# A change to a kernel

A Trainium2 kernel in raw Bass. Each change is traced through the code before it is run; then its result is given, and at the end why.

## The inputs

From the reference program:

~~~python
D_MODEL = 1024
BATCH = 1
SEQ = 1024
DEPTH = 1
GRID_W = 64
CTX_LEN = 256
N_MOD = 6
DIFF_HEADS = 4
DIFF_DH = 64
DIFF_VD = 2 * DIFF_DH
ATTN_WIDTH = DIFF_HEADS * DIFF_VD
HY_WIDTH = D_MODEL - ATTN_WIDTH
HY_ORDER = 2
HY_DIRS = 2
HY_EMB_DIM = 33
HY_BANDS = (HY_EMB_DIM - 1) // 2
HY_FILTER_ORDER = 64
HY_DECAY_TARGET = 1e-2
HY_FAST_DECAY_PCT = 0.3
HY_SLOW_DECAY_PCT = 1.5
Q_COLS = DIFF_HEADS * 2 * DIFF_DH
K_COLS = Q_COLS
V_COLS = ATTN_WIDTH
HY_COLS = (HY_ORDER + 1) * HY_WIDTH
IN_COLS = Q_COLS + K_COLS + V_COLS + HY_COLS
MIX_WIDTH = ATTN_WIDTH + HY_WIDTH
D_FF = 2816
SHORT_CONV = 3
ROPE_BASE = 10000.0
QBLOCK = 128
EPS = 1e-6
F32 = jnp.float32
CHUNK = 64
LEFT_CHUNKS = 8
HEAD_DIM = 64
N_HEADS_A = 8
N_HEADS_B = 8
WIDTH_A = N_HEADS_A * HEAD_DIM
WIDTH_B = N_HEADS_B * HEAD_DIM
MAX_REL = 128
N_REL = 2 * MAX_REL + 1
QUERY_BLOCK = 128
CONV_WIDTH = 3
IN_WIDTH = 3 * WIDTH_A + 3 * WIDTH_B + 2 * D_MODEL
_drawn_inputs = setup_inputs
def setup_inputs(seed=0):
    out = dict(first_inputs(seed))
    for name, value in second_inputs(seed + 1).items():
        if name != "x":
            out[name + "_2"] = value
    return out
def setup_inputs(seed=0):
    import zlib
    import numpy as np
    out = dict(_drawn_inputs(seed))
    spreads = {}
    factors = {'b_mod': 3.11,
     'norm_mix': 8.0,
     'norm_ffn': 8.0,
     'lam_q1': 8.0,
     'lam_k1': 8.0,
     'lam_q2': 5.138,
     'lam_k2': 22.221,
     'subln': 8.0,
     'hy_conv_b': 5.324,
     'hy_freq': 8.0,
     'hy_norm': 8.0,
     'ffn_conv_b': 8.0,
     'norm1_g_2': 5.795,
     'q_norm_g_2': 8.0,
     'k_norm_g_2': 8.0,
     'rel_bias_2': 6.343,
     'norm2_g_2': 3.804,
     'ffn_conv_b_2': 7.855}
    for name, (base, spread) in spreads.items():
        noise = np.random.default_rng([zlib.crc32(name.encode()), seed]).standard_normal(out[name].shape)
        drawn = base * np.exp(spread * noise) if base else spread * noise
        out[name] = __import__('jax').numpy.asarray(drawn.astype(out[name].dtype))
    for name, factor in factors.items():
        out[name] = (out[name] * factor).astype(out[name].dtype)
    return out
~~~

## The kernel

This version passes the check below. Parts that the changes do not touch are left out, as marked.

~~~python
from contextlib import ExitStack
import math
import numpy as np
import concourse.bass as bass
from concourse import mybir
F32 = mybir.dt.float32
F32R = mybir.dt.float32r
ALU = mybir.AluOpType
ACT = mybir.ActivationFunctionType
AX = mybir.AxisListType
DFF = 2816
NF = DFF // 128
EPS = 1e-6
# ... lines 14 to 66 left out
class Signal:
    def __init__(self, sem, by=1):
        self.sem, self.by, self.count, self.final, self.value = sem, by, 0, 0, {}
    def mark(self, *key):
        self.count += self.by
        assert self.final or key not in self.value, key
        assert not self.final or self.value[key] == self.count, key
        self.value[key] = self.count
        return self.sem, self.by
    def at(self, *key):
        assert not self.final or key in self.value, key
        return self.sem, self.value.get(key, self.by)
    def last(self):
        return self.sem, max(self.final, self.by)
# ... lines 81 to 83 left out
    def then_inc(self, *a):
        return self
# ... lines 86 to 92 left out
    def wait_ge(self, sem, value):
        if self.seen.get(id(sem), 0) < value:
            self.seen[id(sem)] = value
            self.x.wait_ge(sem, value)
# ... lines 97 to 124 left out
def after(e, *signals):
    for s in signals:
        e.wait_ge(*s.last())
# ... lines 128 to 153 left out
def load_weights(k, e, upto):
    while k.next_load < min(upto + 1, len(k.sched)):
        j = k.next_load
        name, i, kind = k.sched[j]
        if j >= N_RAW:
# ... lines 159 to 164 left out
            elif before == "first":
                e.wait_ge(*k.sums.at(b + 1, "s4"))
                if (b + 1, "m2") in k.pieces.index:
                    e.wait_ge(*k.low.at(b + 1, "m2"))
            else:
                e.wait_ge(*k.low.at(b, "m4"))
        e.dma_start(k.RAW[:, j % N_RAW, :], k.A["w_" + name][i]).then_inc(*k.raw[j % N_RAW].mark(j))
# ... lines 172 to 174 left out
    before = j - 2 if k.sched[j - 2][2] in PRODUCTS else None
# ... lines 176 to 203 left out
def split_high(k, e, upto, done=None):
    if done is None:
        done = k.pieces.last_of.get(upto - 3, -1)
    last = k.pieces.last_of[min(upto, len(k.sched) - 1)]
# ... lines 208 to 218 left out
def split_low(k, e, upto, done=None):
    if done is None:
        done = k.pieces.last_of.get(upto - 2, -1)
    last = k.pieces.last_of[min(upto, len(k.sched) - 1)]
# ... lines 223 to 261 left out
def blk(i, n=128):
    return slice(i * n, (i + 1) * n)
# ... lines 264 to 272 left out
def pe_start(k, e):
    s, PS, H = k.start, k.PS, k.H
    P = k.pairs_start
    free = {b: [] for b in range(8)}
    def claim(b):
        for x in free[b]:
            e.wait_ge(*x)
# ... lines 280 to 282 left out
    for i in range(3):
        b = P["mlp", i]
        if i == 0:
            e.wait_ge(*k.in_mlp.last())
# ... lines 287 to 291 left out
        free[b] = [s.dve.at("arg", i, 0)]
# ... lines 293 to 302 left out
    for o in range(2):
        for mt in range(8):
            b = P["w", o, mt]
            e.wait_ge(*s.act.at("sin", 2))
            e.wait_ge(*k.in_filter.last())
# ... lines 308 to 342 left out
def act_start(k, e):
    s, PS, H = k.start, k.PS, k.H
    P = k.pairs_start
    e.wait_ge(*k.in_small.last())
    e.activation(k.sg[:, :], k.small[:, SOFF["c"]:SOFF["c"] + 16], ACT.Silu).then_inc(*s.act.mark("silu"))
    e.wait_ge(*s.pe.at("lam"))
    e.activation(k.lamb[:, 0:2], PS[:, 6, 0:2], ACT.Exp).then_inc(*s.act.mark("lam"))
# ... lines 350 to 354 left out
    for o in range(2):
        for mt in range(8):
            q = mt % 2
            e.wait_ge(*k.in_filter.last())
# ... lines 359 to 364 left out
            e.activation(k.win[:, q, :], k.dl[:, blk(o, 1024)], ACT.Exp, scale=k.fcol[:, mt:mt + 1]).then_inc(*s.act.mark("win", o, mt))
# ... lines 366 to 411 left out
def dve_start(k, e):
    s, PS, H = k.start, k.PS, k.H
# ... lines 414 to 418 left out
    e.wait_ge(*k.in_small.last())
    for i in range(2):
        e.tensor_tensor(k.lt[:, i:i + 1], k.sm(f"lam_q{i + 1}", 0, 64), k.sm(f"lam_k{i + 1}", 0, 64), ALU.mult).then_inc(*s.dve.mark("lam_qk", i))
    lamb = k.lamb
    e.wait_ge(*s.act.at("lam"))
    e.tensor_tensor(lamb[:, 2:3], lamb[:, 1:2], lamb[:, 0:1], ALU.subtract).then_inc(*s.dve.mark("lam", 0))
    e.wait_ge(*s.dve.at("lam", 0))
    e.tensor_scalar(lamb[:, 3:4], lamb[:, 2:3], LAM_INIT, None, ALU.subtract).then_inc(*s.dve.mark("lam", 1))
    e.tensor_scalar(lamb[:, 4:5], k.sm("subln"), 1.0 - LAM_INIT, None, ALU.mult).then_inc(*s.dve.mark("subln"))
    e.memset(k.w23[:, :], 0.0).then_inc(*s.dve.mark("w23"))
    a0, a1 = k.mlp_arg, k.mlp_turn
    for i in range(3):
        e.wait_ge(*s.pe.at("mlp", i))
        e.tensor_scalar(a0, PS[:, P["mlp", i], :], k.sm(f"hy_b{i + 1}"), k.sm("hy_freq"), ALU.add, ALU.mult).then_inc(*s.dve.mark("arg", i, 0))
# ... lines 433 to 447 left out
    for o in range(2):
        for mt in range(8):
# ... lines 450 to 465 left out
        for i in range(8):
            split_low(k, e, unit + 2)
            unit += 1
            if o == 1 and i == 0:
                for h in range(2):
                    rx = k.Rx[:, blk(h, 512)]
                    e.wait_ge(*s.pe.at("rx", h))
                    e.tensor_scalar(rx, PS[:, P["rx",] + h, :], 1.0 / 1024, EPS, ALU.mult, ALU.add).then_inc(*s.dve.mark("rx", h))
# ... lines 474 to 476 left out
                e.tensor_scalar(k.Rc[:, :], PS[:, P["rc",], 0:256], 1.0 / 1024, EPS, ALU.mult, ALU.add).then_inc(*s.dve.mark("rc"))
# ... lines 478 to 502 left out
        for mt in range(8):
# ... lines 504 to 530 left out
def sp_start(k, e):
    s, A = k.start, k.A
    e.dma_start(k.small[:, :], A["small"][:, :]).then_inc(*k.in_small.mark(0))
    e.dma_start(k.ident[:, :], A["ident"][:, :]).then_inc(*k.in_small.mark(1))
    e.dma_start(k.zf[:, :], A["zf"][:, :]).then_inc(*k.in_mlp.mark(0))
    e.dma_start(k.w1[:, :], A["hy_w1"][:, :]).then_inc(*k.in_mlp.mark(1))
    e.wait_ge(*s.dve.at("w23"))
    for a in range(2):
        for b in range(2):
            at = slice(64 * b, 64 * b + 64)
            e.dma_start(k.w23[at, 128 * a + 64 * b:128 * a + 64 * b + 64], A[f"hy_w{a + 2}"][:, :]).then_inc(*k.in_mlp.mark(2 + 2 * a + b))
    e.dma_start(k.fcol[:, :], A["fcol"][:, :]).then_inc(*k.in_filter.mark(0))
    e.dma_start(k.w4[0:64, :], A["hy_w4"][:, :]).then_inc(*k.in_filter.mark(1))
    e.dma_start(k.w4[64:128, :], A["hy_w4"][:, :]).then_inc(*k.in_filter.mark(2))
    e.dma_start(k.dl[:, :], A["deltas"][:, :]).then_inc(*k.in_filter.mark(3))
    load_weights(k, e, 3)
    e.dma_start(k.xc0, A["ctxT"].rearrange("k p n -> p k n")).then_inc(*k.in_ctx.mark(0))
    for i in range(8):
        e.dma_start(k.X[:, i, :], A["xT"][i]).then_inc(*k.in_x[i].mark(0))
# ... lines 550 to 567 left out
    before = k.slots_qkv[key][1]
# ... lines 569 to 574 left out
def pe_qkv(k, e, free):
    s, PS, H, Hc = k.qkv, k.PS, k.H, k.Hc
    P = k.pairs_qkv
    def claim(b):
        for x in free[b]:
            e.wait_ge(*x)
# ... lines 581 to 595 left out
    free[6] = [k.start.act.at("lam")]
    free[7] = [k.start.dve.at("modc")]
# ... lines 598 to 622 left out
    free[0], free[1] = [s.dve.at("vc")], [s.act.at("vc")]
    def rope(n):
        sl = k.slots_qkv["rope", n, 0][0]
        e.wait_ge(*k.in_rope.last())
# ... lines 627 to 639 left out
        free[b] = free[b + 1] = [s.act.at("rope", n)]
# ... lines 641 to 661 left out
        free[b] = free[b + 1] = [s.dve.at("hy", n, 1)]
# ... lines 663 to 667 left out
    free[7] = [s.dve.at("modx")]
    return free
def act_qkv(k, e):
    s, PS, H, Hc = k.qkv, k.PS, k.H, k.Hc
# ... lines 672 to 695 left out
    for n in range(8):
# ... lines 697 to 701 left out
        e.activation(k.ev[:, sl, :], k.two(P["qk", n]), ACT.Copy, scale=0.125 if n < 4 else 1.0).then_inc(*s.act.mark("rope", n))
# ... lines 703 to 705 left out
    for n in range(12):
# ... lines 707 to 711 left out
        e.activation(o, k.two(P["hy", n]), ACT.Identity, bias=k.small[:, cb + n:cb + n + 1], scale=k.small[:, cw + 12 + n:cw + 13 + n]).then_inc(*s.act.mark("hy", n))
# ... lines 713 to 715 left out
def dve_qkv(k, e):
    s, PS, H, Hc = k.qkv, k.PS, k.H, k.Hc
# ... lines 718 to 772 left out
    def rope(n):
        a, b = k.slots_qkv["rope", n, 0][0], k.slots_qkv["rope", n, 1][0]
        e.wait_ge(*k.in_rope.last())
# ... lines 776 to 825 left out
def pool_qkv(k, e):
    s = k.qkv
    def store(key, dst, src):
        sl = k.slots_qkv[key][0]
        before = k.slots_qkv[key][1]
        if before and not (before[0] == "rope" and before[2] == 1):
            e.wait_ge(*k.st_ev[sl].at(*before))
        e.dma_start(dst, src).then_inc(*k.st_ev[sl].mark(*key))
# ... lines 834 to 844 left out
    def rope(n):
        a, b = k.slots_qkv["rope", n, 0][0], k.slots_qkv["rope", n, 1][0]
        e.wait_ge(*k.in_rope.last())
# ... lines 848 to 871 left out
def sp_qkv(k, e):
    load_weights(k, e, 37)
    after(e, *k.start.every(), *k.st_ko)
    e.dma_start(k.xc, k.A["ctxT"].rearrange("k p n -> p k n")).then_inc(*k.in_ctx.mark(1))
    e.dma_start(k.rope[:, :, :], k.A["rope"][:, :, :]).then_inc(*k.in_rope.mark(0))
    e.dma_start(k.perm[:, :], k.A["perm"][:, :]).then_inc(*k.in_rope.mark(1))
# ... lines 878 to 883 left out
def pe_att1(k, e, free):
    s, PS = k.att1, k.PS
    def claim(b):
        for x in free[b]:
            e.wait_ge(*x)
# ... lines 889 to 906 left out
        free[6] = [(s.dve if c else s.act).at("turn", j, c)]
# ... lines 908 to 949 left out
def act_att1(k, e):
    s, PS, H = k.att1, k.PS, k.H
    st, E, O, sq = k.st1, k.E1, k.O1t, k.sq1
# ... lines 953 to 968 left out
    def leave(g):
# ... lines 970 to 976 left out
        e.activation(sq[:, g % 2, :], p, ACT.Square).then_inc(*s.act.mark("sq", g))
    def norms(g):
# ... lines 979 to 981 left out
        if g:
            if g >= 3:
                e.wait_ge(*s.pool.at("o", g - 3))
            e.activation(k.Rb1[:, (g - 1) % 2, :], PS[:, 7, 0:256], ACT.Copy, scale=k.lamb[:, 4:5]).then_inc(*s.act.mark("r", g - 1))
# ... lines 986 to 1002 left out
def dve_att1(k, e):
    s, PS = k.att1, k.PS
# ... lines 1005 to 1013 left out
    def combine(j):
# ... lines 1015 to 1017 left out
        e.reciprocal(st[:, sj, 3:4], st[:, sj, 2:3]).then_inc(*s.dve.mark("inv", j))
        e.wait_ge(*s.dve.at("inv", j))
        e.scalar_tensor_tensor(st[:, sj, 4:5], fac[:, 2, j:j + 1], st[:, sj, 3:4], k.lamb[:, 3:4], ALU.mult, ALU.mult).then_inc(*s.dve.mark("lam", j))
# ... lines 1021 to 1029 left out
    def squares_of(g):
        at = blk(g, 2)
        e.scalar_tensor_tensor(fac[:, 3, at], fac[:, 2, at], EPS, fac[:, 2, at], ALU.mult, ALU.mult).then_inc(*s.dve.mark("eps", g))
# ... lines 1033 to 1066 left out
def pe_hyena(k, e, free):
    s, PS, H, QR = k.hyena, k.PS, k.H, k.QR
    def claim(b):
        for x in free[b]:
            e.wait_ge(*x)
    for o in range(2):
# ... lines 1073 to 1093 left out
        for ft in range(8):
            j, uh, ul = take(k, e, "dinv", ft)
            e.wait_ge(*s.dve.at("q_lo", o, ft))
            for c in range(4):
# ... lines 1098 to 1102 left out
                if ft == 7:
                    x.then_inc(*s.pe.mark("inv", o, c))
# ... lines 1105 to 1112 left out
def act_hyena(k, e):
    s, PS, H, QR = k.hyena, k.PS, k.H, k.QR
    after(e, *k.att1.every())
    unit = k.unit_hyena
    for o in range(2):
        for b in range(8):
            pm, st = b // 4, b % 4
            if o:
                e.wait_ge(*s.pe.at("inv", 0, 3))
# ... lines 1122 to 1132 left out
    for c in range(4):
# ... lines 1134 to 1138 left out
        e.activation(k.tp[:, min(c, 1), :], k.z[:, c, :], ACT.Square).then_inc(*s.act.mark("sq", c))
# ... lines 1140 to 1147 left out
def dve_hyena(k, e):
    s, PS, H, QR = k.hyena, k.PS, k.H, k.QR
# ... lines 1150 to 1152 left out
    for o in range(2):
# ... lines 1154 to 1200 left out
        for c in range(4):
# ... lines 1202 to 1205 left out
            e.wait_ge(*s.pe.at("inv", o, c))
# ... lines 1207 to 1217 left out
    for c in range(1, 4):
        e.wait_ge(*s.act.at("sq", c))
# ... lines 1220 to 1222 left out
    for h in range(2):
        for c in range(5):
            if h == 0 and c in (0, 2):
# ... lines 1226 to 1229 left out
                e.tensor_scalar(r, PS[:, 6 + c // 2, :], 1.0 / 512, EPS, ALU.mult, ALU.add).then_inc(*s.dve.mark("norm", c // 2))
                e.wait_ge(*s.act.at("norm", c // 2))
                e.reciprocal(r, r).then_inc(*s.dve.mark("norm_inv", c // 2))
            if c < 4:
                y = z[:, c, blk(h, 512)]
                e.wait_ge(*s.dve.at("norm_inv", h))
                e.scalar_tensor_tensor(y, y, k.sm("hy_norm", c), kt[:, 0, blk(h, 512)], ALU.mult, ALU.mult).then_inc(*s.dve.mark("out", h, c))
# ... lines 1237 to 1315 left out
def pe_halves(k, e, O, free):
    s, PS, H = O.s, k.PS, k.H
    def claim(b):
        for x in free[b]:
            e.wait_ge(*x)
# ... lines 1321 to 1363 left out
def act_halves(k, e, O):
    s, H = O.s, k.H
    for t, (n, h) in enumerate(O.seq):
# ... lines 1367 to 1369 left out
        e.activation(k.acc2[:, h, :] if n == 0 else k.xt[:, t % 4, :], res(k, n, h), ACT.Square).then_inc(*s.act.mark("sq", t))
# ... lines 1371 to 1381 left out
    return e.activation(to, x, ACT.Identity, bias=O.shcol(i))
# ... lines 1383 to 1386 left out
def factor(k, e, O, h):
# ... lines 1388 to 1391 left out
    e.tensor_scalar(k.R2[:, :], k.PS[:, 6 + h, :], 1.0 / 1024, EPS, ALU.mult, ALU.add).then_inc(*s.dve.mark("norm", h))
    e.wait_ge(*s.act.at("norm", h))
    e.reciprocal(k.R2[:, :], k.R2[:, :]).then_inc(*s.dve.mark("norm_inv", h))
def scaled(k, e, O, i, h):
    s, x = O.s, res(k, i, h)
    e.wait_ge(*s.dve.at("norm_inv", h))
    e.wait_ge(*k.st_res[h].at(s, 7))
    e.scalar_tensor_tensor(x, x, O.gcol(i), k.R2[:, :], ALU.mult, ALU.mult).then_inc(*s.dve.mark("o", i, h))
def dve_halves(k, e, O):
    s, PS, H = O.s, k.PS, k.H
# ... lines 1402 to 1407 left out
    for t, (n, h) in enumerate(O.seq):
# ... lines 1409 to 1421 left out
        e.wait_ge(*s.act.at("sq", t))
        if n:
            a = k.acc2[:, h, :]
            e.wait_ge(*(s.dve.at("acc", h, n - 1) if n > 1 else s.act.at("sq", O.seq.index((0, h)))))
# ... lines 1426 to 1450 left out
def store_res(k, e, O, t):
    n, h = O.seq[t]
    e.wait_ge(*O.s.dve.at("x", t))
    e.dma_start(k.d_res[n][:, blk(h, 512)], res(k, n, h)).then_inc(*k.st_res[h].mark(O.s, n))
# ... lines 1455 to 1544 left out
    s, PS, O = F.s, k.PS, F.O
# ... lines 1546 to 1549 left out
        free[b] = [up_left(F, x, i)]
# ... lines 1551 to 1566 left out
    free = half_sum(k, e, O, free, 1)
# ... lines 1568 to 1581 left out
def act_up(k, e, F):
    s, PS, O = F.s, k.PS, F.O
# ... lines 1584 to 1589 left out
    def middle(i, ab):
# ... lines 1591 to 1603 left out
        e.activation(k.cv2[:, :] if ab else k.hid2[:, i % KEEP, :], k.rows[:, ab, :], ACT.Identity,
                     bias=k.small[:, cb + f:cb + f + 1], scale=w).then_inc(*s.act.mark("middle", i, ab))
# ... lines 1606 to 1656 left out
def dve_up(k, e, F):
    s, PS, O = F.s, k.PS, F.O
# ... lines 1659 to 1706 left out
    for i in range(NF):
# ... lines 1708 to 1710 left out
        e.wait_ge(*s.pe.at("m6", i))
# ... lines 1712 to 1714 left out
        e.tensor_tensor(u2, PS[:, up_bank("m6", i), :], s1, ALU.add).then_inc(*s.dve.mark("u2", i))
# ... lines 1716 to 1735 left out
        e.wait_ge(*s.pe.at("m2", i))
# ... lines 1737 to 1739 left out
        e.tensor_tensor(rows[:, 0, 0:512], PS[:, up_bank("m2", i), :], s1, ALU.add).then_inc(*s.dve.mark("c11", i))
# ... lines 1741 to 1745 left out
        e.wait_ge(*s.pe.at("m4", i))
        e.tensor_tensor(rows[:, 1, 0:512], PS[:, up_bank("m4", i), :], u2, ALU.add).then_inc(*s.dve.mark("c21", i))
# ... lines 1748 to 1787 left out
def pe_down(k, e, F, free):
    s, PS = F.s, k.PS
    held = []
    for n in range(2 * NF):
        hf, first, last = n // NF, n % NF == 0, n % NF == NF - 1
# ... lines 1793 to 1813 left out
        free[dt] = [s.dve.at("x", 1, d)]
# ... lines 1815 to 1830 left out
    s, PS, dt = F.s, k.PS, ORDER[d]
# ... lines 1832 to 1851 left out
def load_hidden(k, e, F, m):
    n = LOADED[m]
    f, h = DOWN[n % NF], n // NF
    e.wait_ge(*F.s.pe.at("m6", NF - 1))
# ... lines 1856 to 1859 left out
def mid_store(k, e, F, h):
    for d, dt in enumerate(ORDER):
        e.wait_ge(*F.s.dve.at("x", h, d))
        e.dma_start(k.d_res[dt][:, blk(h, 512)], res(k, dt, h)).then_inc(*k.st_res[h].mark(k.mid, d))
def pool_down(k, e, F):
# ... lines 1865 to 1867 left out
    for hf in range(2):
        for a in range(2):
            e.wait_ge(*s.pe.at("m4", NF - 1))
# ... lines 1871 to 1877 left out
    else:
# ... lines 1879 to 1882 left out
        e.wait_ge(*k.st_out.last())
def mid_slot(k, d, w):
    return k.mt[:, (2 * d + w) % 4, :]
def mid_squares(k, e, F, h, d):
    s, dt = k.mid, ORDER[d]
    e.wait_ge(*F.s.dve.at("x", h, d))
    for w in range(2):
# ... lines 1890 to 1896 left out
        e.activation(k.accs[:, w, :] if d == 0 else mid_slot(k, d, w), res(k, dt, h), ACT.Square,
                     scale=k.sm("final_norm", dt) if w else 1.0).then_inc(*s.act.mark("sq", h, d, w))
def mid_add(k, e, F, h, d):
    s = k.mid
    for w in range(2):
        e.wait_ge(*s.act.at("sq", h, d, w))
        e.wait_ge(*(s.dve.at("acc", h, d - 1, w) if d > 1 else s.act.at("sq", h, 0, w)))
        e.tensor_tensor(k.accs[:, w, :], k.accs[:, w, :], mid_slot(k, d, w), ALU.add).then_inc(*s.dve.mark("acc", h, d, w))
def mid_sum(k, e, F, free, h):
    s = k.mid
    for w in range(2):
# ... lines 1908 to 1911 left out
        e.matmul(k.PS[:, b, :], k.ones[:, :], k.accs[:, w, :], start=True, stop=True).then_inc(*s.pe.mark("sum", h, w))
        free[b] = [s.dve.at("fac", h, 2 if w else 1)]
# ... lines 1914 to 1918 left out
def mid_factor(k, e, F, h):
    s, PS, r, r1 = k.mid, k.PS, k.RR[:, 0, :], mid_r1(k, h)
# ... lines 1921 to 1923 left out
    e.tensor_scalar(r, PS[:, ORDER[0], :], EPS / 1024, EPS * EPS, ALU.mult, ALU.add).then_inc(*s.dve.mark("fac", h, 0))
    e.tensor_scalar(r1, PS[:, ORDER[0], :], 1.0 / 1024, EPS, ALU.mult, ALU.add).then_inc(*s.dve.mark("fac", h, 1))
# ... lines 1926 to 1928 left out
def mid_roots(k, e, h):
    s = k.mid
    e.wait_ge(*s.dve.at("fac", h, 2))
    e.activation(k.RR[:, 0, :], k.RR[:, 0, :], ACT.Sqrt).then_inc(*s.act.mark("r", h))
    e.wait_ge(*s.dve.at("fac", h, 1))
    e.activation(mid_r1(k, h), mid_r1(k, h), ACT.Sqrt).then_inc(*s.act.mark("r1", h))
def mid_inverse(k, e, h):
    e.wait_ge(*k.mid.act.at("r", h))
    e.reciprocal(k.RR[:, 0, :], k.RR[:, 0, :]).then_inc(*k.mid.dve.mark("r", h))
def mid_rows(k, e, i, h):
# ... lines 1939 to 1941 left out
    e.wait_ge(*k.st_res[h].at(s, 7))
    e.scalar_tensor_tensor(x, x, k.gsc[:, 24 + i:25 + i], k.RR[:, 0, :], ALU.mult, ALU.mult).then_inc(*s.dve.mark("o", i, h))
def mid_high(k, e, i, h):
    e.wait_ge(*k.mid.dve.at("o", i, h))
    e.activation(k.H[:, 0, i, blk(h, 512)], res(k, i, h), ACT.Copy).then_inc(*k.mid.act.mark("hi", i, h))
def mid_low(k, e, i, h):
    e.wait_ge(*k.mid.act.at("hi", i, h))
    e.tensor_tensor(k.H[:, 1, i, blk(h, 512)], res(k, i, h), k.H[:, 0, i, blk(h, 512)].bitcast(F32), ALU.subtract).then_inc(*k.mid.dve.mark("lo", i, h))
# ... lines 1950 to 1968 left out
def act_mid_sum(k, e, x, q):
    e.wait_ge(*k.mid.dve.at(x, q))
    if x == "t1":
        e.wait_ge(*k.proj2.pe.at("v", 1, 1, 3))
    e.activation(block(k, x, q)[0], mid_plain(k, x, q), ACT.Copy).then_inc(*k.mid.act.mark("hi", x, q))
def dve_mid_sum_low(k, e, x, q):
    s = k.mid
# ... lines 1976 to 1982 left out
def pe_values(k, e, F, h, free):
    s, PS, H = k.proj2, k.PS, k.H
    for vs in range(2):
        for u_ in range(4):
            j, uh, ul = take(k, e, "proj2", 32 + 4 * vs + u_)
            for i in range(4 * h, 4 * h + 4):
                b = v_bank(h, vs, i)
                for q in range(2):
                    kt = 2 * u_ + q
                    e.wait_ge(*k.mid.dve.at("lo", kt, h))
# ... lines 1993 to 2003 left out
def act_values(k, e, h, vs):
    s = k.proj2
    for i in (4 * h + 1, 4 * h + 3):
        ev2_free(k, e, ("v", vs, i // 2))
        e.wait_ge(*s.pe.at("v", h, vs, 3))
        e.activation(k.ev2[:, k.slots_proj2["v", vs, i // 2][0], 512:1024], k.PS[:, v_bank(h, vs, i), :], ACT.Copy).then_inc(*s.act.mark("v", vs, i))
def dve_values(k, e, h, vs):
    s = k.proj2
    for i in (4 * h, 4 * h + 2):
        ev2_free(k, e, ("v", vs, i // 2))
        e.wait_ge(*s.pe.at("v", h, vs, 3))
        e.tensor_copy(k.ev2[:, k.slots_proj2["v", vs, i // 2][0], 0:512], k.PS[:, v_bank(h, vs, i), :]).then_inc(*s.dve.mark("v", vs, i))
def pool_values(k, e, h):
    s = k.proj2
    for vs in range(2):
        for i in (4 * h, 4 * h + 2):
            e.wait_ge(*s.dve.at("v", vs, i))
            e.wait_ge(*s.act.at("v", vs, i + 1))
            store_ev2(k, e, ("v", vs, i // 2), k.d_v2[vs][i:i + 2].rearrange("t p n -> p t n"),
                      k.ev2[:, k.slots_proj2["v", vs, i // 2][0], :].rearrange("p (t n) -> p t n", t=2))
# ... lines 2024 to 2057 left out
def dve_mid(k, e, F):
    s = k.mid
# ... lines 2060 to 2115 left out
def dve_mid_inverses(k, e, h):
    s = k.mid
# ... lines 2118 to 2120 left out
P2 = [(0, 1), (8, 9), (2, 3), (10, 11), (4, 5), (12, 13), (6, 7), (14, 15)] + [(n, n + 1) for n in range(16, 32, 2)]
NP2 = len(P2)
def slots_proj2():
    order = [("v", vs, i) for h in range(2) for vs in range(2) for i in (2 * h, 2 * h + 1)]
    order += [("n", n) for pair in P2 for n in pair]
    return {key: (i % 6, order[i - 6] if i >= 6 else None) for i, key in enumerate(order)}
def ev2_free(k, e, key):
    before = k.slots_proj2[key][1]
# ... lines 2129 to 2131 left out
    sl, before = k.slots_proj2[key]
    if before is not None:
        e.wait_ge(*k.st_ev[sl].at("proj2", *before))
    e.dma_start(dst, src).then_inc(*k.st_ev[sl].mark("proj2", *key))
def rows_of(k, n):
# ... lines 2137 to 2142 stand in the diff
    return i % 2 if x == "m2" else {"m1": 5, "m6": 6, "m5": 7, "m7": 5, "m3": 6, "m4": 7}[x]
def p2_left(s, x, i):
    return s.act.at("s1", i) if x == "m1" else s.dve.at({"m6": "u2", "m5": "c22", "m7": "u3", "m2": "c11", "m3": "c12", "m4": "c21"}[x], i)
def pe_proj2(k, e, F, free):
    s, PS = k.proj2, k.PS
    def claim(b):
# ... lines 2149 to 2173 stand in the diff
        j = p2_unit(k, i)
        assert k.sched[j][0:2] == ("proj2", n1) and k.next_unit == j - 1
        k.next_unit += 2
        for x in PRODUCTS["full"]:
            w, f, b = take_part(k, e, j, x), FACTOR[x], p2_bank(x, i)
            claim(b)
            for q in range(4):
                e.wait_ge(*mid_block_ready(k, f, q))
                hi, lo = block(k, f, q)
                y = mm3(e, PS[:, b, :], w[0][:, blk(q)], w[1][:, blk(q)], hi, lo, q == 0, q == 3)
# ... lines 2184 to 2196 stand in the diff
    def by(i, x):
        split_high_by(k, e, (p2_unit(k, i), x))
    def finish(i):
        for a, n in enumerate(P2[i]):
# ... lines 2201 to 2207 stand in the diff
                e.activation(k.sqt[:, a, :], rows_of(k, n), ACT.Square).then_inc(*s.act.mark("sq", n))
            elif n < 12:
                e.activation(rows_of(k, n), rows_of(k, n), ACT.Copy, scale=0.125).then_inc(*s.act.mark("p", n))
            elif n >= 16:
                e.activation(rows_of(k, n), rows_of(k, n), ACT.Sigmoid).then_inc(*s.act.mark("p", n))
    for i in range(NP2):
# ... lines 2214 to 2220 left out
        by(i, "m6")
        by(i, "m5")
        if normed(i - 1):
            e.wait_ge(*s.dve.at("m", i - 1))
            e.activation(k.rq[:, :], k.rq[:, :], ACT.Sqrt).then_inc(*s.act.mark("m", i - 1))
        by(i, "m7")
# ... lines 2227 to 2249 stand in the diff
        e.wait_ge(*s.pe.at("m6", i))
        e.wait_ge(*s.act.at("s1", i))
# ... lines 2252 to 2259 stand in the diff
        if i:
            e.wait_ge(*s.dve.at("c12", i - 1))
        e.tensor_tensor(u4, PS[:, p2_bank("m5", i), :], u2, ALU.add).then_inc(*s.dve.mark("u4", i))
# ... lines 2263 to 2270 stand in the diff
        e.tensor_tensor(u2, PS[:, p2_bank("m7", i), :], u2, ALU.add).then_inc(*s.dve.mark("u3", i))
        e.wait_ge(*s.dve.at("u3", i))
        ev2_free(k, e, ("n", n1))
        e.tensor_tensor(b[:, 512:1024], PS[:, p2_bank("m5", i), :], u2, ALU.add).then_inc(*s.dve.mark("c22", i))
        if normed(i - 1):
            e.wait_ge(*s.act.at("m", i - 1))
            e.reciprocal(k.rq[:, :], k.rq[:, :]).then_inc(*s.dve.mark("inv", i - 1))
        by(i, "m7")
# ... lines 2279 to 2292 stand in the diff
                e.wait_ge(*k.mid.dve.at("r1", h))
                e.scalar_tensor_tensor(x, x, k.sm("final_norm", m), r1_done(k, h), ALU.mult, ALU.mult).then_inc(*s.dve.mark("x", m, h))
        e.wait_ge(*s.pe.at("m4", i))
        e.tensor_tensor(b[:, 0:512], PS[:, p2_bank("m4", i), :], u2, ALU.add).then_inc(*s.dve.mark("c21", i))
        by(i, "m4")
    for a, c in ((0, 5), (5, 8)):
        e.wait_ge(*k.in_bias[a // 5].at(a))
# ... lines 2300 to 2305 left out
    at = k.in_pair[s]
    e.dma_start(k.k2[:, s, :], k.d_qk2[8 * br + 4 + p]).then_inc(*at.mark(n, 0))
    e.dma_start(k.v2[:, s], k.d_v2[br][:, :, blk(p)].rearrange("t p n -> p t n")).then_inc(*at.mark(n, 1))
def pool_proj2(k, e):
    s = k.proj2
# ... lines 2311 to 2317 stand in the diff
                e.wait_ge(*s.dve.at("c21" if a else "c12", i))
            store_ev2(k, e, ("n", n), k.d_qk2[n] if n < 16 else k.d_g[n - 16], rows_of(k, n))
    def load_x(m):
# ... lines 2321 to 2349 stand in the diff
    for m in range(16):
        e.wait_ge(*k.st_ev[k.slots_proj2["n", m][0]].at("proj2", "n", m))
    e.wait_ge(*s.pe.at("m7", NP2 - 1))
    load_queries(k, e, 0)
    load_pair(k, e, 0)
    e.dma_start(k.B[:, 0:5, :], k.A["bias2"][0:5].rearrange("h p n -> p h n")).then_inc(*k.in_bias[0].mark(0))
    load_queries(k, e, 1)
    load_pair(k, e, 1)
    e.wait_ge(*s.pe.at("m4", NP2 - 1))
    e.dma_start(k.B[:, 5:8, :], k.A["bias2"][5:8].rearrange("h p n -> p h n")).then_inc(*k.in_bias[1].mark(5))
    e.wait_ge(*s.dve.at("x", 7, 1))
    e.dma_start(k.d_x[7], k.xs[:, 1, :]).then_inc(*k.st_xs[1].mark(7))
    store(NP2 - 1)
def sp_proj2(k, e):
# ... lines 2364 to 2371 stand in the diff
NG = NU // 2
def span(br, t):
    lo = max(0, t - 4) if br == 0 else 0
# ... lines 2375 to 2410 left out
def pe_att2(k, e, free):
    s, PS = k.att2, k.PS
    def claim(b):
        for x in free[b]:
            e.wait_ge(*x)
    def scores(u):
        br, p, t = UNITS[u]
        lo, n = span(br, t)
        pn, g, at = 4 * br + p, u // 2, score_at(u)
        e.wait_ge(*k.in_pair[pn % 2].at(pn, 1))
        e.wait_ge(*k.in_q[g % 2].at(g))
        for a in range(0, n, 512):
            w = min(512, n - a)
            for hh in range(2):
                b, r = 2 * hh + (at + a) // 512, slice(64 * hh, 64 * hh + 64)
                claim(b)
# ... lines 2427 to 2436 left out
    def turn(u, xs):
        br, p, t = UNITS[u]
        for x in xs:
# ... lines 2440 to 2442 left out
            claim(b)
            for i, hh in enumerate(heads):
                e.wait_ge(*(s.act.at("exp", u, hh) if br == 0 else s.pool.at("w", u, hh)))
                src = k.E2 if br == 0 else k.Sc
                for q in range(w):
                    y = e.transpose(PS[:, b, blk(w * i + q)], src[:, slot(u, hh), blk(c + q)], k.ident[:, :])
            y.then_inc(*s.pe.mark("turn", u, x))
            free[b] = [turned(k, u, x)]
    def values_of(g, half):
# ... lines 2452 to 2455 left out
        if half == 0:
# ... lines 2457 to 2459 left out
            claim(b)
        for i, (kb, cols) in list(enumerate(sums))[m * half:m + m * half]:
            for hh in range(2):
                r = slice(64 * hh, 64 * hh + 64)
                x = e.matmul(PS[r, b, cols], k.v2[:, pn % 2, kb, r], k.WT2[:, g % 2, hh, kb, cols], start=(i == 0), stop=(i == 2 * m - 1),
                             skip_group_check=True)
        if half == 0:
            return
        free[b] = [s.dve.at("o", g) if br == 0 else s.dve.at("o_lo", g)]
        if br == 0:
            e.wait_ge(*s.dve.at("inv", 2 * g + 1))
            for i in range(2):
                for hh in range(2):
                    c = 2 * hh + i
                    x = e.matmul(PS[64 * hh:64 * hh + 64, b, blk(2 + i)], k.rr[:, g % 2, c:c + 1].to_broadcast([128, 64]), k.ident[:, :],
                                 start=True, stop=True, skip_group_check=True)
# ... lines 2476 to 2488 left out
def act_att2(k, e):
    s, PS, H = k.att2, k.PS, k.H
    st, E, Sc = k.st2, k.E2, k.Sc
    after(e, *k.proj2.every(), *k.st_ev)
    def exponents(u, hh):
        br, p, t = UNITS[u]
        n, sl = span(br, t)[1], slot(u, hh)
        if br == 0:
            ev = E[:, sl, 0:n]
            e.wait_ge(*s.dve.at("max", u, hh))
            if u >= 3:
                e.wait_ge(*s.dve.at("inv", u - 3))
# ... lines 2501 to 2505 left out
        e.activation(E[:, sl, 0:n], z, ACT.Sigmoid, scale=-1.0).then_inc(*s.act.mark("keep", u, hh))
        e.wait_ge(*s.dve.at("biased", NU // 2 - 1, 1))
        e.activation(Sc[:, sl, 0:n], z, ACT.Sigmoid).then_inc(*s.act.mark("take", u, hh))
    def turn(u, xs):
        for x in xs:
            if x < len(k.turns_att2[u]) and k.turns_att2[u][x][4] == "act":
                to, src = turn_out(k, u, x)
# ... lines 2513 to 2515 left out
                e.activation(to, src, ACT.Copy).then_inc(*s.act.mark("turn", u, x))
# ... lines 2517 to 2530 left out
    for hh in range(2):
# ... lines 2532 to 2553 left out
def dve_att2(k, e):
    s, PS, H = k.att2, k.PS, k.H
# ... lines 2556 to 2567 left out
    def inverse(u):
# ... lines 2569 to 2571 left out
        for hh in range(2):
# ... lines 2573 to 2575 left out
            if hh:
                x.then_inc(*s.dve.mark("inv", u))
# ... lines 2578 to 2582 left out
    def turn(u, xs):
        for x in xs:
            if x < len(k.turns_att2[u]) and k.turns_att2[u][x][4] == "dve":
                to, src = turn_out(k, u, x)
# ... lines 2587 to 2589 left out
                e.tensor_copy(to, src).then_inc(*s.dve.mark("turn", u, x))
    def scale(g):
        e.wait_ge(*s.act.at("r", g))
        e.tensor_tensor(k.Rb2[:, :], PS[:, 6 + g % 2, 0:256], k.Rb2[:, :], ALU.mult).then_inc(*s.dve.mark("o", g))
    def low(g):
        br, p, t = UNITS[2 * g]
        at = blk(t // 2, 256)
# ... lines 2597 to 2600 left out
        for hh in range(2):
            biased(u, hh)
    for u in range(NU + 4):
# ... lines 2604 to 2617 left out
        if u >= 4 and u % 2 == 0 and u - 4 < NU:
            (scale if UNITS[u - 4][0] == 0 else low)(u // 2 - 2)
# ... lines 2620 to 2644 left out
def pe_branch(k, e, free):
    s, PS, H = k.branch, k.PS, k.H
    def claim(b):
        for x in free[b]:
            e.wait_ge(*x)
    for n in range(8):
        j, uh, ul = take(k, e, "br", n)
        for br in range(2):
            b = 2 * ((2 * n + br) % 4)
            for h in range(2):
                claim(b + h)
# ... lines 2656 to 2710 left out
    free = pe_start(k, e)
    free = pe_qkv(k, e, free)
    free = pe_att1(k, e, free)
    free = pe_hyena(k, e, free)
    free = pe_halves(k, e, k.O1, free)
    free = pe_up(k, e, k.F1, free)
    free = pe_down(k, e, k.F1, free)
    free = pe_proj2(k, e, k.F1, free)
    free = pe_att2(k, e, free)
    free = pe_branch(k, e, free)
    free = pe_halves(k, e, k.O2, free)
    free = pe_up(k, e, k.F2, free)
# ... lines 2723 to 2780 left out
def build(nc, A, OUT):
    with ExitStack() as ctx:
        k = K()
        k.A, k.OUT = A, OUT
# ... lines 2785 to 2787 left out
        k.out1, k.ffn1, k.mid, k.proj2 = Stage(sem, "out1"), Stage(sem, "ffn1"), Stage(sem, "mid"), Stage(sem, "proj2")
        k.att2, k.branch, k.out2, k.ffn2 = Stage(sem, "att2"), Stage(sem, "branch"), Stage(sem, "out2"), Stage(sem, "ffn2")
        stages = [k.start, k.qkv, k.att1, k.hyena, k.out1, k.ffn1, k.mid, k.proj2, k.att2, k.branch, k.out2, k.ffn2]
        k.high, k.low, k.sums = Signal(sem("weights_high")), Signal(sem("weights_low")), Signal(sem("weights_sums"))
        landed = []
        def dma(name):
            landed.append(Signal(sem(name), 16))
            return landed[-1]
# ... lines 2796 to 2802 stand in the diff
        k.in_z = [dma(f"in_z{i}") for i in range(4)]
        k.in_kt = [dma(f"in_kt{i}") for i in range(2)]
        k.in_pair = [dma(f"in_pair{i}") for i in range(2)]
# ... lines 2806 to 2811 stand in the diff
        k.nothing = (k.low.sem, 1)
        base = -(-nc.sbuf_base // 64) * 64
        place = [base]
# ... lines 2815 to 2823 left out
        k.ident, k.ones = keep("ident", [128, 128]), keep("ones", [128, 128])
        k.modx, k.modc, k.gsc = keep("modx", [128, 48]), keep("modc", [128, 16]), keep("gsc", [128, 40])
        k.lamb, k.csl, k.sg, k.lt = keep("lamb", [128, 8]), keep("csl", [128, 8, 2]), keep("sgc", [128, 16]), keep("lt", [64, 2])
        rest = place[0]
        def stage(at, *tensors):
            out = []
            for name, shape, dt in tensors:
                out.append(nc.alloc_sbuf_tensor_at(name, shape, dt, offset=rest + at))
                at += -(-4 * math.prod(shape[1:]) // 32) * 32
            assert rest + at <= nc.sbuf_usable_end, (name, rest + at)
            return out
        k.X, k.Rx, k.Rc = stage(0, ("Xp", [128, 8, 1024], F32), ("Rx", [128, 1024], F32), ("Rc", [128, 256], F32))
        k.w4, k.dl, k.zf, k.w1, k.w23, k.fcol, k.h3, k.win, k.hw, k.eo, k.ks, k.ko = stage(
# ... lines 2837 to 2842 left out
        k.q1, k.k1, k.v1, k.Hc, k.rope, k.perm = stage(
# ... lines 2844 to 2847 left out
        k.E1, k.sq1, k.Rb1, k.st1, k.fac1, k.power1 = stage(
            74752, ("E1", [128, 2, 2, 1280], F32), ("sq1", [128, 2, 256], F32), ("Rb1", [128, 2, 256], F32), ("st1", [128, 2, 8], F32),
            ("fac1", [128, 4, 32], F32), ("power1", [128, 2], F32))
        k.WT1, k.O1t = stage(0, ("WT1", [128, 2, 10, 256], F32), ("O1t", [128, 4, 256], F32))
        k.QR, k.tp = stage(0, ("QR", [128, 2, 8, 1024], F32R), ("tp", [128, 2, 1024], F32))
        k.z, k.kt = stage(74752, ("z", [128, 4, 1024], F32), ("kt", [128, 2, 1024], F32))
        k.HT, = stage(0, ("HT", [128, 3, 2, 4, 512], F32R))
        k.HTf, k.SX, k.s1, k.u2, k.u4, k.rows, k.cv2, k.hs2, k.hid2 = stage(
# ... lines 2856 to 2858 left out
        k.s1pre, k.xt, k.acc2, k.R2 = stage(73728, ("s1pre", [128, 6, 512], F32), ("xt", [128, 4, 512], F32),
                                            ("acc2r", [128, 2, 512], F32), ("R2r", [128, 512], F32))
        k.q2, k.k2, k.v2, k.Sc, k.E2, k.WT2, k.identr, k.maskr, k.Rb2, k.rr, k.st2 = stage(
            0, ("q2", [128, 2, 256], F32), ("k2", [128, 2, 1024], F32), ("v2", [128, 2, 8, 128], F32), ("Sc2", [128, NS, 1024], F32),
# ... lines 2863 to 2871 stand in the diff
        k.PS = ctx.enter_context(nc.psum_tensor("PS", [128, 8, 512], F32))
        k.mv = k.PS[:, 7, 0:96].rearrange("p (j c) -> p c j", c=2)
        def two(b):
            return k.PS[:, b:b + 2, :].rearrange("p a n -> p (a n)")
        def sm(name, i=0, p=128):
            return k.small[0:p, SOFF[name] + i:SOFF[name] + i + 1]
        def scr(name, shape):
            return nc.dram_tensor(name, shape, F32, kind="Internal").ap()
        k.two, k.sm = two, sm
        k.d_K, k.d_q, k.d_k = scr("scr_K", [16, 128, 1024]), scr("scr_q", [4, 128, 1024]), scr("scr_k", [4, 128, 1280])
# ... lines 2882 to 2887 stand in the diff
        k.first_rest = [j for j, name in enumerate(names) if name == "wmodr"]
        k.unit_hyena, k.unit_proj2, k.unit_branch = names.index("dfwd"), names.index("proj2"), names.index("br")
        k.pairs_start, k.pairs_qkv, k.slots_qkv = pairs_start(), pairs_qkv(), slots_qkv()
# ... lines 2891 to 2897 left out
        k.O1 = Half(k.out1, "wout", A["xT"], lambda n: k.modx[:, 16 + n:17 + n], at_qkv, 3, names.index("wout"),
                    lambda i: k.gsc[:, 16 + i:17 + i], lambda i: k.modx[:, 24 + i:25 + i])
        k.F1 = Up(k.ffn1, "up", "down", False, lambda n: k.modx[:, 40 + n:41 + n], k.O1, names.index("up"))
        k.O2 = Half(k.out2, "wout2", k.d_x, None, at_branch, 0, names.index("wout2"), lambda i: sm("norm2_g_2", i), None)
# ... lines 2902 to 2915 left out
def constants():
    f64, f32 = np.float64, np.float32
    K = {}
    K["ident"] = np.eye(128, dtype=f32)
# ... lines 2920 to 2922 left out
    K["bones"] = b
    K["mask2"] = np.where(np.arange(128)[None, :] < np.arange(128)[:, None], 0.0, -1e30).astype(f32)
    inv = (f32(10000.0) ** (-np.arange(16, dtype=f32) / f32(16))).astype(f32)
# ... lines 2926 to 2929 left out
    for p in range(128):
# ... lines 2931 to 2933 left out
        ang = (pos * inv[i]).astype(f32)
# ... lines 2935 to 3024 left out
def kernel(**inputs):
# ... lines 3026 to 3029 left out
    A, feed = {}, {}
    for n, a in arrays.items():
        A[n] = nc.dram_tensor(f"in_{n}", a.shape, mybir.dt.from_np(a.dtype), kind="ExternalInput").ap()
        feed[f"in_{n}"] = a
    OUT = nc.dram_tensor("out_0", (8, 128, 1024), F32, kind="ExternalOutput").ap()
    build(nc, A, OUT)
# ... lines 3036 to 3038 left out
~~~

## The check

Each version is built for the chip and then run in the instruction-level simulator with its race detector on. The run must end, and the outputs must be finite and agree with the reference within bounds. A version can fail by a data race, a semaphore race, a deadlock, NaN or inf, wrong values, a read of memory that it has not written, or a refusal by the build. The simulator fills memory that was never written with NaN and refuses most reads of bytes that still belong to an earlier tile. The race detector takes semaphore waits and drains, with what follows from them, as order. Queue order serves between TensorE's matmuls and transposes, except in the row-tile case below; on another engine it does not order a compute instruction's write after an earlier compute instruction's read, whatever the distance. It also counts as data races, when nothing orders them, two engines on one PSUM bank and 32-partition quadrant, reads included; two matmuls from different row tiles of one tiling mode into one bank and quadrant; and two Pool instructions in which different Q7 cores both read or both write the same 16 partitions, the cores being counted from each operand's start partition. A wait on an engine's compute instruction covers its earlier compute instructions. Most reads of SBUF or PSUM bytes last written under another tensor's name are refused, padding included.

## Change 1, to the kernel above

~~~diff
--- before.py
+++ after.py
@@ -2137,6 +2137,8 @@
     return k.ev2[:, k.slots_proj2["n", n][0], :]
 def normed(i):
     return 0 <= i < NP2 and P2[i][0] < 8
+def residual_rows(i):
+    return [0, 1] if i == NP2 - 7 else [i - NP2 + 8] if i > NP2 - 7 else []
 def p2_unit(k, i):
     return k.unit_proj2 + 16 + 2 * i + 1
 def p2_bank(x, i):
@@ -2149,25 +2151,15 @@
         for x in free[b]:
             e.wait_ge(*x)
     def square_sums(i):
-        e.wait_ge(*k.in_bones.last())
+        e.wait_ge(*s.dve.at("sel", 2))
         claim(2)
         for a, n in enumerate(P2[i]):
             e.wait_ge(*s.act.at("sq", n))
             for t in range(8):
-                x = e.matmul(PS[:, 2, 16 * a + 2 * t:16 * a + 2 * t + 2], k.sqt[:, a, blk(t)], k.bones[:, 0:128:64], start=True, stop=True)
+                c = 8 * a + t
+                x = e.matmul(PS[0:32, 2, 0:128], k.sel[:, blk(c, 32)], k.sqt[:, a, blk(t)], start=c == 0, stop=c == 15)
         x.then_inc(*s.pe.mark("sq", i))
         free[2] = [s.dve.at("m", i)]
-    def spread(i, a):
-        e.wait_ge(*s.dve.at("inv", i))
-        for h in range(2):
-            claim(3 + h)
-            for t in range(4 * h, 4 * h + 4):
-                for hh in range(2):
-                    c = 16 * a + 2 * t + hh
-                    x = e.matmul(PS[64 * hh:64 * hh + 64, 3 + h, blk(t % 4)], k.rq[:, c:c + 1].to_broadcast([128, 64]), k.ident[:, :],
-                                 start=True, stop=True, skip_group_check=True)
-            free[3 + h] = [s.dve.at("n", P2[i][a], h)]
-        x.then_inc(*s.pe.mark("spread", P2[i][a]))
     free = pe_values(k, e, F, 0, free)
     free = pe_values(k, e, F, 1, free)
     for i, (n0, n1) in enumerate(P2):
@@ -2184,13 +2176,8 @@
             y.then_inc(*s.pe.mark(x, i))
             k.used[j, x] = s.pe.at(x, i)
             free[b] = [p2_left(s, x, i)]
-            if normed(i - 1):
-                if x == "m6":
-                    square_sums(i - 1)
-                elif x == "m2":
-                    spread(i - 1, 0)
-                elif x == "m4":
-                    spread(i - 1, 1)
+            if normed(i - 1) and x == "m6":
+                square_sums(i - 1)
     return free
 def act_proj2(k, e):
     s = k.proj2
@@ -2201,7 +2188,7 @@
             e.wait_ge(*s.dve.at("c21" if a else "c12", i))
             if n < 8:
                 if normed(i - 2):
-                    e.wait_ge(*s.pe.at("sq", i - 2))
+                    e.wait_ge(*s.dve.at("n", P2[i - 2][a]))
                 elif i == 0:
                     for q in range(4):
                         e.wait_ge(*k.mid.dve.at("lo", "t1", q))
@@ -2227,23 +2214,25 @@
         by(i, "m2")
         by(i, "m3")
         by(i, "m4")
-    e.wait_ge(*k.in_bones.last())
+    e.wait_ge(*k.in_mask.last())
+    e.wait_ge(*s.pe.at("sq", 6))
     e.activation(k.identr[:, :], k.ident[:, :], ACT.Copy).then_inc(*s.act.mark("identr"))
     e.activation(k.maskr[:, :], k.mask2[:, :], ACT.Copy).then_inc(*s.act.mark("mask"))
     finish(NP2 - 1)
 def dve_proj2(k, e):
     s, PS = k.proj2, k.PS
     e.tensor_scalar(k.lamb[:, 5:6], k.sm("q_norm_g_2"), 0.125, None, ALU.mult).then_inc(*s.dve.mark("q_gain"))
+    e.memset(k.sel[:, :], 0.0).then_inc(*s.dve.mark("sel", 0))
+    e.wait_ge(*s.dve.at("sel", 0))
+    e.memset(k.sel[0:64, 0:511:34], 1.0).then_inc(*s.dve.mark("sel", 1))
+    e.memset(k.sel[64:128, 1:512:34], 1.0).then_inc(*s.dve.mark("sel", 2))
     def by(i, x):
         split_low_by(k, e, (p2_unit(k, i), x))
     def scale(i, a):
-        n = P2[i][a]
-        e.wait_ge(*s.pe.at("spread", n))
+        n, r = P2[i][a], rows_of(k, P2[i][a])
+        e.wait_ge(*k.in_rq[a].at(i, 1))
         e.wait_ge(*s.dve.at("q_gain"))
-        e.wait_ge(*s.act.at("sq", n))
-        for h in range(2):
-            r = rows_of(k, n)[:, blk(h, 512)]
-            e.scalar_tensor_tensor(r, r, k.lamb[:, 5:6] if n < 4 else k.sm("k_norm_g_2"), PS[:, 3 + h, :], ALU.mult, ALU.mult).then_inc(*s.dve.mark("n", n, h))
+        e.scalar_tensor_tensor(r, r, k.lamb[:, 5:6] if n < 4 else k.sm("k_norm_g_2"), k.sqt[:, a, :], ALU.mult, ALU.mult).then_inc(*s.dve.mark("n", n))
     for i, (n0, n1) in enumerate(P2):
         s1, u2, u4, a, b = k.s1p[:, :], k.u2p[:, :], k.u4p[:, :], rows_of(k, n0), rows_of(k, n1)
         by(i, "m1")
@@ -2252,8 +2241,6 @@
         if i:
             e.wait_ge(*s.dve.at("c21", i - 1))
         e.tensor_tensor(u2, PS[:, p2_bank("m6", i), :], s1, ALU.add).then_inc(*s.dve.mark("u2", i))
-        if normed(i - 2):
-            scale(i - 2, 1)
         by(i, "m6")
         e.wait_ge(*s.pe.at("m5", i))
         e.wait_ge(*s.dve.at("u2", i))
@@ -2263,8 +2250,8 @@
         if normed(i - 1):
             e.wait_ge(*s.pe.at("sq", i - 1))
             if i > 2:
-                e.wait_ge(*s.pe.at("spread", P2[i - 3][1]))
-            e.tensor_scalar(k.rq[:, :], PS[:, 2, 0:32], 1.0 / 64, EPS, ALU.mult, ALU.add).then_inc(*s.dve.mark("m", i - 1))
+                e.wait_ge(*k.st_rq.at(i - 3))
+            e.tensor_scalar(k.rq[:, :], PS[0:32, 2, 0:128], 1.0 / 64, EPS, ALU.mult, ALU.add).then_inc(*s.dve.mark("m", i - 1))
         by(i, "m5")
         e.wait_ge(*s.pe.at("m7", i))
         e.wait_ge(*s.dve.at("u4", i))
@@ -2279,14 +2266,15 @@
         e.wait_ge(*s.pe.at("m2", i))
         ev2_free(k, e, ("n", n0))
         e.tensor_tensor(a[:, 0:512], PS[:, p2_bank("m2", i), :], s1, ALU.add).then_inc(*s.dve.mark("c11", i))
+        if normed(i - 2):
+            scale(i - 2, 0)
         by(i, "m2")
         e.wait_ge(*s.pe.at("m3", i))
         e.tensor_tensor(a[:, 512:1024], PS[:, p2_bank("m3", i), :], u4, ALU.add).then_inc(*s.dve.mark("c12", i))
-        if normed(i - 1):
-            scale(i - 1, 0)
+        if normed(i - 2):
+            scale(i - 2, 1)
         by(i, "m3")
-        if i >= NP2 - 8:
-            m = i - NP2 + 8
+        for m in residual_rows(i):
             e.wait_ge(*k.in_xs[m % 2].at(m))
             for h in range(2):
                 x = k.xs[:, m % 2, blk(h, 512)]
@@ -2311,7 +2299,7 @@
     def store(i):
         for a, n in enumerate(P2[i]):
             if n < 8:
-                e.wait_ge(*s.dve.at("n", n, 1))
+                e.wait_ge(*s.dve.at("n", n))
             elif n < 12 or n >= 16:
                 e.wait_ge(*s.act.at("p", n))
             else:
@@ -2321,29 +2309,42 @@
         if m >= 2:
             e.wait_ge(*k.st_xs[m % 2].at(m - 2))
         e.dma_start(k.xs[:, m % 2, :], k.d_res[m]).then_inc(*k.in_xs[m % 2].mark(m))
+    def load_factors(i):
+        e.wait_ge(*k.st_rq.at(i))
+        for a in range(2):
+            e.wait_ge(*s.pe.at("sq", i))
+            for hh in range(2):
+                to = k.sqt[64 * hh:64 * hh + 64, a, :].rearrange("p (t n) -> p t n", t=8)
+                c = 16 * a + hh
+                e.dma_start(to, k.d_rq[i // 2][c:c + 15:2].partition_broadcast(64)).then_inc(*k.in_rq[a].mark(i, hh))
     pool_values(k, e, 0)
     pair_sums(k, e, p2_unit(k, 0))
     pool_values(k, e, 1)
     pair_sums(k, e, p2_unit(k, 1))
     for i in range(NP2):
-        if normed(i - 2):
-            store(i - 2)
         if i and not normed(i - 1):
             store(i - 1)
-        if i == NP2 - 8:
-            e.wait_ge(*s.pe.at("sq", 6))
-            for h in range(2):
-                e.wait_ge(*k.st_res[h].at(k.mid, 7))
-            load_x(0)
-            load_x(1)
-        if i > NP2 - 8:
-            m = i - NP2 + 7
+        if normed(i - 1):
+            e.wait_ge(*s.dve.at("inv", i - 1))
+            e.dma_start(k.d_rq[i // 2], k.rq[:, :]).then_inc(*k.st_rq.mark(i - 1))
+        for m in residual_rows(i - 1):
             e.wait_ge(*s.dve.at("x", m, 1))
             e.dma_start(k.d_x[m], k.xs[:, m % 2, :]).then_inc(*k.st_xs[m % 2].mark(m))
             if m + 2 < 8:
                 load_x(m + 2)
         if i + 2 < NP2:
             pair_sums(k, e, p2_unit(k, i + 2))
+        if normed(i - 1):
+            load_factors(i - 1)
+        if normed(i - 2):
+            store(i - 2)
+        if i == NP2 - 8:
+            for n in P2[6]:
+                e.wait_ge(*s.dve.at("n", n))
+            for h in range(2):
+                e.wait_ge(*k.st_res[h].at(k.mid, 7))
+            load_x(0)
+            load_x(1)
     for vs in range(2):
         for i in range(4):
             e.wait_ge(*k.st_ev[k.slots_proj2["v", vs, i][0]].at("proj2", "v", vs, i))
@@ -2364,8 +2365,7 @@
     load_weights(k, e, k.unit_proj2 + 15)
     for h in range(2):
         e.wait_ge(*k.mid.dve.at("o", 7, h))
-    e.dma_start(k.bones[:, :], k.A["bones"][:, :]).then_inc(*k.in_bones.mark(0))
-    e.dma_start(k.mask2[:, :], k.A["mask2"][:, :]).then_inc(*k.in_bones.mark(1))
+    e.dma_start(k.mask2[:, :], k.A["mask2"][:, :]).then_inc(*k.in_mask.mark(0))
 NS = 6
 UNITS = [(br, p, t) for br in range(2) for p in range(4) for t in range(8)]
 NU = len(UNITS)
@@ -2796,7 +2796,7 @@
         k.raw = [dma(f"raw{i}") for i in range(N_RAW)]
         k.in_small, k.in_mlp, k.in_filter, k.in_ctx = dma("in_small"), dma("in_mlp"), dma("in_filter"), dma("in_ctx")
         k.in_x = [dma(f"in_x{i}") for i in range(8)]
-        k.in_rope, k.in_bones, k.in_bias = dma("in_rope"), dma("in_bones"), [dma(f"in_bias{i}") for i in range(2)]
+        k.in_rope, k.in_mask, k.in_bias = dma("in_rope"), dma("in_mask"), [dma(f"in_bias{i}") for i in range(2)]
         k.st_ko = [dma(f"st_ko{i}") for i in range(4)]
         k.st_ev = [dma(f"st_ev{i}") for i in range(6)]
         k.in_head = [dma(f"in_head{i}") for i in range(2)]
@@ -2806,6 +2806,7 @@
         k.in_q = [dma(f"in_q{i}") for i in range(2)]
         k.in_gate = [dma(f"in_gate{i}") for i in range(4)]
         k.st_out, k.in_res2 = dma("st_out"), dma("in_res2")
+        k.st_rq, k.in_rq = dma("st_rq"), [dma(f"in_rq{i}") for i in range(2)]
         k.in_xs, k.st_xs = [dma(f"in_xs{i}") for i in range(2)], [dma(f"st_xs{i}") for i in range(2)]
         k.in_xt, k.st_res = [dma(f"in_xt{i}") for i in range(4)], [dma(f"st_res{i}") for i in range(2)]
         k.st_hid, k.in_hid = [dma(f"st_hid{i}") for i in range(KEEP)], [dma(f"in_hid{i}") for i in range(N_HALF)]
@@ -2863,9 +2864,9 @@
             ("E2", [128, NS, 1024], F32), ("WT2", [128, 2, 2, 8, 256], F32), ("identr", [128, 128], F32R), ("maskr", [128, 128], F32R),
             ("Rb2", [128, 256], F32), ("rr", [128, 2, 4], F32), ("st2", [128, NS, 2], F32))
         k.B = k.Sc[:, :, :].rearrange("p s n -> p (s n)")[:, 0:5120].rearrange("p (h n) -> p h n", h=8)
-        k.RR, k.mt, k.accs, k.ev2, k.bones, k.mask2, k.rq = stage(
+        k.RR, k.mt, k.accs, k.ev2, k.mask2, k.rq, k.sel = stage(
             55296, ("RR", [128, 3, 512], F32), ("mt", [128, 4, 512], F32), ("accs", [128, 2, 512], F32),
-            ("ev2", [128, 6, 1024], F32), ("bones", [128, 128], F32), ("mask2", [128, 128], F32), ("rq", [128, 32], F32))
+            ("ev2", [128, 6, 1024], F32), ("mask2", [128, 128], F32), ("rq", [32, 128], F32), ("sel", [128, 512], F32))
         k.s1p, k.u2p, k.u4p, k.sqt = stage(55296, ("s1p", [128, 512], F32), ("u2p", [128, 512], F32), ("u4p", [128, 512], F32), ("sqt", [128, 2, 1024], F32))
         k.xs, = stage(61440, ("xs", [128, 2, 1024], F32))
         k.mixed, k.gt = stage(0, ("mixed", [128, 8, 1024], F32), ("gt", [128, 4, 1024], F32))
@@ -2882,6 +2883,7 @@
         k.d_v, k.d_hy, k.d_x = scr("scr_v", [10, 128, 512]), scr("scr_hy", [12, 128, 1024]), scr("scr_x", [8, 128, 1024])
         k.d_res, k.d_hid = scr("scr_res", [8, 128, 1024]), scr("scr_hid", [NF - KEEP, 128, 1024])
         k.d_qk2, k.d_v2, k.d_g = scr("scr_qk2", [16, 128, 1024]), scr("scr_v2", [2, 8, 128, 512]), scr("scr_g", [16, 128, 1024])
+        k.d_rq = scr("scr_rq", [4, 32, 128])
         k.sched = schedule()
         k.pieces = Pieces(k.sched)
         names = [name for name, _, _ in k.sched]
~~~

### Trace

1. The hunks, in the diff's order.
   - `residual_rows` is new.
   - `square_sums` becomes 16 accumulating matmuls into `PS[0:32, 2, 0:128]` with `k.sel`. `spread` on banks 3 and 4 goes, with its two calls.
   - In `finish`, the wait on `pe sq i-2` becomes `dve n P2[i-2][a]`.
   - ACT's tail waits on `in_mask` and `pe sq 6` before it writes `identr` and `maskr`.
   - DVE gains three memsets of `sel`. `scale` reads `sqt` after `in_rq`, and both its calls now stand in trip i for pair i-2. `rq` becomes [32,128] and waits on `st_rq`.
   - Pool's stores are reordered. It stores `rq` to `d_rq`, `load_factors` broadcasts it into `sqt`, and the `xs` loads move.
   - SP drops the `bones` load. New names are `in_mask`, `st_rq`, `in_rq`, `sel` and `d_rq`; the stage at 55296 is laid out anew.

2. `sel` contents. `sel[0:64, 0:511:34]` touches columns 0, 34, ..., 510 (16 of them) and `sel[64:128, 1:512:34]` touches 1, 35, ..., 511. Block c holds columns 32c to 32c+31, so 34c is local column 2c and 34c+1 is 2c+1. With c = 8a+t, row 16a+2t+hh of the output gets the half-sum of tile t for head hh, and all other rows get an added zero. For c=15 the rows are 30 and 31, inside 32. The zero memset is waited on (`sel 0`) before the ones; the two ones-writes use disjoint partitions, and PE waits on `sel 2`, which covers the earlier ones.

3. Accumulation in bank 2. `start=c == 0` clears the bank's bits in quadrant 0, and c=1..15 add. Does another group enter bank 2 meanwhile? `p2_bank` gives 0, 1, 5, 6 and 7 only, and `square_sums` runs after a product has ended. The `claim(2)` of the next pair waits on `dve m`, the reader. The operands are F32 in SBUF, K=128, M=32, N=128: legal. DVE reads the same 32 partitions into `rq`, which has 32 partitions.

4. Layout of the new stage. RR 55296 to 61440, mt to 69632, accs to 73728, ev2 to 98304, mask2 to 98816, rq to 99328, sel to 101376. The att2 stage: q2 2048, k2 10240, v2 18432, Sc 43008, E2 67584, WT2 100352, identr 100864, maskr 101376. So `identr` and `maskr` cover sel columns 256 to 511. Does ACT overwrite sel while PE reads it? The normed pairs are i = 0, 2, 4, 6, so `sq 6` is the last reader, and `e.wait_ge(*s.pe.at("sq", 6))` stands before the copy. Rb2 already lies higher than 101376, so the space fits.

5. First write of `sel`. Its bytes belonged to earlier stages, for instance `R2r` (98304 to 100352). DVE memsets after its mid work, whose value copies wait on PE's `v` matmuls, later than all of `pe_down`. The lines of `dve_mid` and the offset of the `HTf` stage are left out; nothing printed puts a live reader there.

6. `rq` over trips. m is written in trips 1, 3, 5, 7. In trip 3, `st_rq.at(0)` (16) is waited; in trip 5 key 2 (32); in trip 7 key 4 (48). ACT's Sqrt waits on m, the reciprocal on ACT's m, and Pool's store on `inv i-1`. Every in-place step has its wait.

7. `load_factors`. For a=1, hh=1, c=17: rows 17, 19, ..., 31, eight rows of 128, broadcast to 64 partitions, shape [64,8,128], against `sqt[64:128, 1]` seen as (t n). Rows match step 2. `d_rq[i // 2]` uses 0..3. Pool waits for the full store through `st_rq.at(i)`, as the Trainium skill requires for a DMA that reads what another DMA wrote. The two DMAs raise `in_rq[a]` by 32 per pair, and DVE waits for key (i,1): 32, 64, 96, 128. Can a later increment stand in? The next load needs `sq i+2`, which needs ACT's squares, which wait on `dve n` of this pair. Ordered.

8. `sqt` hazards. ACT squares, PE reads, the DMA overwrites after `pe sq i`, DVE reads, ACT writes again after `dve n`. The removed wait on `act sq` in `scale` is implied: in_rq follows st_rq, inv, m, pe sq, act sq. The scaled row is thus not changed under ACT's read. Both SBUF inputs start at partition 0.

9. `xs` shares 61440 to 69632 with `sqt`. `load_x(0)` and `load_x(1)` come at the end of Pool trip 8 after `dve n` of 6 and 7, the last readers, issued in DVE trip 8. Rows: DVE trip 9 takes 0 and 1, trip 10 row 2, trip 15 row 7. Pool trip 10 stores 0 and 1 and loads 2 and 3; trip 13 stores 4 and loads 6; trip 14 loads 7; trip 15 stores 6, and the tail stores 7. No row is missed.

10. Deadlock over slots. DVE trip 3 needs pair 0 stored (slots repeat every three pairs); Pool stores it at the end of trip 2, after `dve n` from DVE trip 2. Pair 2 is stored in Pool trip 4 and needed in DVE trip 5; pair 3 goes out at the head of trip 4. Marks in one slot keep order: 0 then 3, 2 then 5, 4 then 7.

11. Deadlock through `pair_sums`. DVE trip 2 at `scale(0, 0)` waits for Pool trip 1, which runs `pair_sums` of pair 3 first. Could that wait on a split that DVE makes later in trip 2? The lines of `pair_sums` and of the split depth are left out, so this cannot be closed from print. The low splits of pair 2 run ahead of PE's use, and PE's `m2` of trip 2 must be done before `scale(0, 0)`, so only `m3` and `m4` of pair 2 could still be outstanding. Pool trip 1's wait on `inv 0` is met in DVE trip 1, after c22. ACT's `finish(2)`, which waits on `dve n` of pair 0, needs only DVE trip 2. No cycle shows.

12. Removed pieces. Without `spread`, banks 3 and 4 keep the value copies as their free conditions, and att2 claims them. `in_bones` has no other printed user; `mask2` alone is read, after `in_mask`. `("n", n)` is now one key, used by `store`, `finish` and the tail of trip 8 alike.

13. Weighing. The riskiest new access is the DMA into `sqt` over squares that PE reads, closed by `e.wait_ge(*s.pe.at("sq", i))` in `load_factors`; next is `identr` over `sel`, closed by the wait on `sq 6`. What remains open is the unseen split depth behind step 11, where a hang would be the first failure. The forecast is a pass.

Verdict before the run: it passes the check (chance of passing: 80 in 100).

### Result

The version passed the check. It also gave the right result on a Trainium2 chip.

## Why change 1 passed

A near version failed with a data race:

~~~text
RaceCondition: Single-core race (core 0)
READ(mask2_126) without proper synchronization with prior op WRITE(identr_116) which is Activation instruction #1035, but this READ is only synchronized with Activation instructions through #1032.
Prior Instruction I-23504 : ACT Activation wait:S[in_mask]>=16 out=[dt.float32r@identr_116_set:[[128, 128], [1, 128]]] in=[dt.float32@ident_54_set:[[128, 128], [1, 128]], 0, 1, 0] func=ActivationFunctionType.Copy  update:S[proj2_act_out]++1
[cut]
~~~

From that version to this one (the hunks that bear on the fault; one other is left out):

~~~diff
--- before.py
+++ after.py
@@ -2864,7 +2865,7 @@
             ("Rb2", [128, 256], F32), ("rr", [128, 2, 4], F32), ("st2", [128, NS, 2], F32))
         k.B = k.Sc[:, :, :].rearrange("p s n -> p (s n)")[:, 0:5120].rearrange("p (h n) -> p h n", h=8)
-        k.RR, k.mt, k.accs, k.ev2, k.sel, k.mask2, k.rq = stage(
+        k.RR, k.mt, k.accs, k.ev2, k.mask2, k.rq, k.sel = stage(
             55296, ("RR", [128, 3, 512], F32), ("mt", [128, 4, 512], F32), ("accs", [128, 2, 512], F32),
-            ("ev2", [128, 6, 1024], F32), ("sel", [128, 512], F32), ("mask2", [128, 128], F32), ("rq", [32, 128], F32))
+            ("ev2", [128, 6, 1024], F32), ("mask2", [128, 128], F32), ("rq", [32, 128], F32), ("sel", [128, 512], F32))
         k.s1p, k.u2p, k.u4p, k.sqt = stage(55296, ("s1p", [128, 512], F32), ("u2p", [128, 512], F32), ("u4p", [128, 512], F32), ("sqt", [128, 2, 1024], F32))
         k.xs, = stage(61440, ("xs", [128, 2, 1024], F32))
~~~

The place that could most easily break is the end of `act_proj2`, where `identr` and `maskr` of the next stage are written while proj2 tensors share those bytes. In the printed layout `identr` holds 100352 to 100864 and `maskr` 100864 to 101376.

In the near version `sel` came right after `ev2`, so it held 98304 to 100352 and pushed `mask2` to 100352 to 100864, exactly `identr`. The first copy overwrote the mask that the second one reads. The message names that pair: a read of `mask2_126` against the write of `identr_116`, instruction #1035, with the read synchronised only through #1032. A wait alone would not have mended it: the second copy would still have read bytes last written under `identr`'s name, which the check refuses, and which hold the identity in place of the mask.

Here the order is `mask2`, `rq`, `sel`: 98304 to 98816, to 99328, to 101376. `mask2` now lies below `identr`, under `WT2`. The two copies instead cover `sel` columns 256 to 511, which blocks 8 to 15 of `square_sums` read. `e.wait_ge(*s.pe.at("sq", 6))` stands before the copies, and pair 6 is the last normed pair, so its mark covers every reader of `sel`. The rule comes from the check's text: semaphore waits count as order, and a wait on an engine's compute instruction covers its earlier compute instructions.

The trace in hindsight. Step 4 decided it: it summed both stages, placed `identr` and `maskr` on the upper half of `sel`, and closed that with the `sq 6` wait. It listed `mask2` as ending at 98816 but did not say that this keeps it clear of `identr`, which is the near version's fault.

Steps 5 and 11 rested on left-out lines: who last read the bytes of `sel`, and whether `pair_sums` could close a cycle with the low splits. The pass settles both for the simulator; the run on the chip gave the right result as well. Step 13 ranked the DMA into `sqt` above the `sel` overlap, and both were closed by waits.

To carry over. When a tensor is added to or moved within a hand-placed stage, add up the offsets against the next stage's tensors that are written early, and check each overlapped tensor's last reader, including a reader that follows on the same engine.
